# Loading the page-table registers at kernel start, with the page table fetched on the other DMA queue and the register loads placed between the start-up DMAs

A Trainium2 kernel in Tile, reviewed for correctness before it was run.

## The reference

~~~python
import math
import jax, jax.numpy as jnp
from jax import lax
import numpy as np
D_MODEL = 1024
BATCH = 1
SEQ = 256
DEPTH = 2
DEC_BATCH = 8
DEC_SEQ = 1
PAST_LEN = 256
PAGE_SIZE = 128
HEAD_DIM = 64
MIX_WIDTH = D_MODEL
A_HEADS = (MIX_WIDTH // 2) // HEAD_DIM
A_WIDTH = A_HEADS * HEAD_DIM
B_WIDTH = MIX_WIDTH - A_WIDTH
B_GROUPS = 4
B_GROUP_DIM = B_WIDTH // B_GROUPS
CHUNK = 128
MOBA_BLOCK = 256
MOBA_TOPK = 3
ROPE_THETA = 500000.0
ROPE_DIMS = HEAD_DIM // 4
C_HEADS = (MIX_WIDTH // 2) // HEAD_DIM
C_WIDTH = C_HEADS * HEAD_DIM
D_WIDTH = MIX_WIDTH - C_WIDTH
POOL_WINDOWS = (2, 4, 8, 16)
POOL_GROUPS = len(POOL_WINDOWS)
POOL_GROUP_DIM = D_WIDTH // POOL_GROUPS
POOL_STATE = max(POOL_WINDOWS) - 1
Q_BLOCK = 128
D_FF = ((8 * D_MODEL // 3 + 255) // 256) * 256
CONV_W = 3
EPS = 1e-6
kernel_name = "moba_gmlp_stickbreaking_pool_convffn_step"
def rmsnorm(x, g):
    xf = x.astype(jnp.float32)
    y = xf * lax.rsqrt(jnp.mean(xf * xf, axis=-1, keepdims=True) + EPS)
    return (y * g).astype(x.dtype)
def layer_norm(x, g):
    xf = x.astype(jnp.float32)
    mu = jnp.mean(xf, axis=-1, keepdims=True)
    xc = xf - mu
    y = xc * lax.rsqrt(jnp.mean(xc * xc, axis=-1, keepdims=True) + EPS)
    return (y * g).astype(x.dtype)
def rope_partial(x, pos):
    half = ROPE_DIMS // 2
    inv_freq = ROPE_THETA ** (-(jnp.arange(half, dtype=jnp.float32) * 2.0 / ROPE_DIMS))
    ang = pos.astype(jnp.float32)[:, None] * inv_freq[None, :]
    cos = jnp.cos(ang)[None, :, None, :]
    sin = jnp.sin(ang)[None, :, None, :]
    xf = x.astype(jnp.float32)
    x1, x2, rest = xf[..., :half], xf[..., half:ROPE_DIMS], xf[..., ROPE_DIMS:]
    out = jnp.concatenate([x1 * cos - x2 * sin, x2 * cos + x1 * sin, rest], axis=-1)
    return out.astype(x.dtype)
def gather_pages(cache, page_table):
    g = cache[page_table]
    db, npg, pg = g.shape[0], g.shape[1], g.shape[2]
    return g.reshape(db, npg * pg, *g.shape[3:])
def moba_attention(q, k, v, q_pos):
    B, Tq, H, dh = q.shape
    L = k.shape[1]
    nb = -(-L // MOBA_BLOCK)
    pad = nb * MOBA_BLOCK - L
    kb = jnp.pad(k, ((0, 0), (0, pad), (0, 0), (0, 0))).reshape(B, nb, MOBA_BLOCK, H, dh)
    vb = jnp.pad(v, ((0, 0), (0, pad), (0, 0), (0, 0))).reshape(B, nb, MOBA_BLOCK, H, dh)
    kmean = jnp.mean(kb.astype(jnp.float32), axis=2)
    topk = min(MOBA_TOPK, nb)
    qb = Q_BLOCK if Tq % Q_BLOCK == 0 else Tq
    nqb = Tq // qb
    qs = q.reshape(B, nqb, qb, H, dh).transpose(0, 1, 3, 2, 4).reshape(B * nqb, H, qb, dh)
    ps = q_pos.reshape(nqb, qb)
    bidx = jnp.repeat(jnp.arange(B, dtype=jnp.int32), nqb)
    jidx = jnp.tile(jnp.arange(nqb, dtype=jnp.int32), B)
    scale = HEAD_DIM ** -0.5
    blk_off = jnp.arange(MOBA_BLOCK, dtype=jnp.int32)
    def one(args):
        qh, bi, ji = args
        pos = ps[ji]
        kbh = kb[bi].transpose(2, 0, 1, 3)
        vbh = vb[bi].transpose(2, 0, 1, 3)
        own = pos // MOBA_BLOCK
        gate = jnp.einsum('hqd,nhd->hqn', qh.astype(jnp.float32), kmean[bi])
        past = jnp.arange(nb)[None, None, :] < own[None, :, None]
        gate = jnp.where(past, gate, -jnp.inf)
        _, top = lax.top_k(gate, topk)
        top_ok = jnp.arange(topk)[None, None, :] < own[None, :, None]
        sel = jnp.concatenate([top, jnp.broadcast_to(own[None, :, None], (H, qb, 1))], axis=-1)
        ok = jnp.concatenate([jnp.broadcast_to(top_ok, (H, qb, topk)), jnp.ones((H, qb, 1), bool)], axis=-1)
        ks = jax.vmap(lambda kh, ih: kh[ih])(kbh, sel)
        vs = jax.vmap(lambda vh, ih: vh[ih])(vbh, sel)
        kpos = sel[..., None] * MOBA_BLOCK + blk_off
        mask = ok[..., None] & (kpos <= pos[None, :, None, None])
        s = jnp.einsum('hqd,hqjsd->hqjs', qh, ks).astype(jnp.float32) * scale
        s = jnp.where(mask, s, -jnp.inf)
        p = jax.nn.softmax(s.reshape(H, qb, -1), axis=-1).reshape(s.shape)
        return jnp.einsum('hqjs,hqjsd->qhd', p.astype(vs.dtype), vs)
    out = lax.map(one, (qs, bidx, jidx))
    return out.reshape(B, Tq, H, dh)
def stick_breaking_attention(q, k, v, q_pos):
    B, Tq, H, dh = q.shape
    L = k.shape[1]
    qb = Q_BLOCK if Tq % Q_BLOCK == 0 else Tq
    nqb = Tq // qb
    qs = q.reshape(B, nqb, qb, H, dh).transpose(1, 0, 2, 3, 4)
    ps = q_pos.reshape(nqb, qb)
    kpos = jnp.arange(L, dtype=jnp.int32)
    scale = HEAD_DIM ** -0.5
    def one(args):
        qh, pos = args
        z = jnp.einsum('bqhd,bkhd->bhqk', qh, k).astype(jnp.float32) * scale
        before = kpos[None, :] < pos[:, None]
        log_keep = jnp.where(before, jax.nn.log_sigmoid(-z), 0.0)
        later = lax.cumsum(log_keep, axis=3, reverse=True) - log_keep
        w = jnp.where(before, jnp.exp(jax.nn.log_sigmoid(z) + later), 0.0)
        return jnp.einsum('bhqk,bkhd->bqhd', w.astype(v.dtype), v)
    out = lax.map(one, (qs, ps))
    return out.transpose(1, 0, 2, 3, 4).reshape(B, Tq, H, dh)
def spatial_gating(u, v, sgu_w, sgu_b):
    B, T, _ = v.shape
    c = min(T, CHUNK)
    nc = T // c
    w = jnp.tril(sgu_w[:, :c, :c])
    vg = v.reshape(B, nc, c, B_GROUPS, B_GROUP_DIM)
    f = jnp.einsum('gts,bnsgd->bntgd', w, vg) + sgu_b[:, :c].T[None, None, :, :, None]
    return u * f.reshape(B, T, B_WIDTH)
def pool_mixer(u_prev, u_new, pos, pool_w, pool_scale):
    B, T, _ = u_new.shape
    P = u_prev.shape[1]
    u_all = jnp.concatenate([u_prev, u_new], axis=1).astype(jnp.float32)
    cs = jnp.pad(jnp.cumsum(u_all, axis=1), ((0, 0), (1, 0), (0, 0)))
    end = cs[:, P + 1:P + 1 + T]
    parts = []
    for g, w in enumerate(POOL_WINDOWS):
        sl = slice(g * POOL_GROUP_DIM, (g + 1) * POOL_GROUP_DIM)
        start = cs[:, P + 1 - w:P + 1 - w + T, sl]
        cnt = jnp.minimum(pos + 1, w).astype(jnp.float32)[None, :, None]
        parts.append((end[..., sl] - start) / cnt)
    pooled = jnp.concatenate(parts, axis=-1) - u_new.astype(jnp.float32)
    pooled = pooled.astype(u_new.dtype).reshape(B, T, POOL_GROUPS, POOL_GROUP_DIM)
    mixed = jnp.einsum('btgc,gcd->btgd', pooled, pool_w).reshape(B, T, D_WIDTH)
    return mixed * pool_scale
def moba_gmlp_mixer(x, pos, past_kv, norm_g, w_in, sgu_gain, sgu_w, sgu_b, w_out):
    B, T, _ = x.shape
    h = rmsnorm(x, norm_g)
    z = h @ w_in
    q, k, v, bu, bv = jnp.split(z, [A_WIDTH, 2 * A_WIDTH, 3 * A_WIDTH, 3 * A_WIDTH + B_WIDTH], axis=-1)
    q = rope_partial(q.reshape(B, T, A_HEADS, HEAD_DIM), pos)
    k = rope_partial(k.reshape(B, T, A_HEADS, HEAD_DIM), pos)
    v = v.reshape(B, T, A_HEADS, HEAD_DIM)
    new_kv = jnp.stack([k, v], axis=2)
    if past_kv is None:
        k_all, v_all = k, v
    else:
        k_all = jnp.concatenate([past_kv[:, :, 0], k], axis=1)
        v_all = jnp.concatenate([past_kv[:, :, 1], v], axis=1)
    a = moba_attention(q, k_all, v_all, pos).reshape(B, T, A_WIDTH)
    bvn = layer_norm(jax.nn.gelu(bv), sgu_gain)
    b_out = spatial_gating(jax.nn.gelu(bu), bvn, sgu_w, sgu_b)
    y = jnp.concatenate([a, b_out], axis=-1) @ w_out
    return x + y, new_kv, bvn
def sb_pool_mixer(x, pos, past_kv, pool_prev, norm_g, w_in, pool_w, pool_scale, w_out):
    B, T, _ = x.shape
    h = rmsnorm(x, norm_g)
    z = h @ w_in
    q, k, v, u = jnp.split(z, [C_WIDTH, 2 * C_WIDTH, 3 * C_WIDTH], axis=-1)
    q = q.reshape(B, T, C_HEADS, HEAD_DIM)
    k = k.reshape(B, T, C_HEADS, HEAD_DIM)
    v = v.reshape(B, T, C_HEADS, HEAD_DIM)
    new_kv = jnp.stack([k, v], axis=2)
    if past_kv is None:
        k_all, v_all = k, v
    else:
        k_all = jnp.concatenate([past_kv[:, :, 0], k], axis=1)
        v_all = jnp.concatenate([past_kv[:, :, 1], v], axis=1)
    c_out = stick_breaking_attention(q, k_all, v_all, pos).reshape(B, T, C_WIDTH)
    d_out = pool_mixer(pool_prev, u, pos, pool_w, pool_scale)
    new_pool = jnp.concatenate([pool_prev, u], axis=1)[:, -POOL_STATE:]
    y = jnp.concatenate([c_out, d_out], axis=-1) @ w_out
    return x + y, new_kv, new_pool
def conv_ffn(x, prev, norm_g, w_gate, w_up, conv_w, conv_b, w_down):
    T = x.shape[1]
    h = rmsnorm(x, norm_g)
    g = h @ w_gate
    g_all = jnp.concatenate([prev, g], axis=1)
    gc = sum(conv_w[i] * g_all[:, i:i + T] for i in range(CONV_W)) + conv_b
    a = jax.nn.gelu(gc) * (h @ w_up)
    return x + a @ w_down, g_all[:, -(CONV_W - 1):]
def setup_inputs(seed: int = 0) -> dict:
    key = jax.random.key(seed)
    ks = jax.random.split(key, 32)
    f32 = jnp.float32
    nrm = lambda k, shape, s: jax.random.normal(k, shape, f32) * s
    n_pages = PAST_LEN // PAGE_SIZE
    n_used = DEC_BATCH * n_pages
    n_phys = n_used + n_used // 4
    perm = jax.random.permutation(ks[0], n_phys)
    page_table = perm[:n_used].reshape(DEC_BATCH, n_pages).astype(jnp.int32)
    in0 = 3 * A_WIDTH + 2 * B_WIDTH
    in1 = 3 * C_WIDTH + D_WIDTH
    return {
        "x_prompt": nrm(ks[1], (BATCH, SEQ, D_MODEL), 1.0),
        "x_sample": nrm(ks[2], (DEC_BATCH, DEC_SEQ, D_MODEL), 1.0),
        "cache_l0_kv": nrm(ks[3], (n_phys, PAGE_SIZE, 2, A_HEADS, HEAD_DIM), 1.0),
        "cache_l1_kv": nrm(ks[4], (n_phys, PAGE_SIZE, 2, C_HEADS, HEAD_DIM), 1.0),
        "page_table": page_table,
        "state_l1_pool": nrm(ks[5], (DEC_BATCH, POOL_STATE, D_WIDTH), 1.0),
        "state_ffn_conv": nrm(ks[6], (DEPTH, DEC_BATCH, CONV_W - 1, D_FF), 1.0),
        "l0_norm": 1.0 + nrm(ks[7], (D_MODEL,), 0.02),
        "l0_w_in": nrm(ks[8], (D_MODEL, in0), D_MODEL ** -0.5),
        "l0_sgu_gain": 1.0 + nrm(ks[9], (B_WIDTH,), 0.02),
        "l0_sgu_w": nrm(ks[10], (B_GROUPS, CHUNK, CHUNK), CHUNK ** -0.5),
        "l0_sgu_b": 1.0 + nrm(ks[11], (B_GROUPS, CHUNK), 0.1),
        "l0_w_out": nrm(ks[12], (MIX_WIDTH, D_MODEL), MIX_WIDTH ** -0.5),
        "l1_norm": 1.0 + nrm(ks[13], (D_MODEL,), 0.02),
        "l1_w_in": nrm(ks[14], (D_MODEL, in1), D_MODEL ** -0.5),
        "l1_pool_w": nrm(ks[15], (POOL_GROUPS, POOL_GROUP_DIM, POOL_GROUP_DIM), POOL_GROUP_DIM ** -0.5),
        "l1_pool_scale": 1.0 + nrm(ks[16], (D_WIDTH,), 0.1),
        "l1_w_out": nrm(ks[17], (MIX_WIDTH, D_MODEL), MIX_WIDTH ** -0.5),
        "ffn_norm": 1.0 + nrm(ks[18], (DEPTH, D_MODEL), 0.02),
        "ffn_w_gate": nrm(ks[19], (DEPTH, D_MODEL, D_FF), D_MODEL ** -0.5),
        "ffn_w_up": nrm(ks[20], (DEPTH, D_MODEL, D_FF), D_MODEL ** -0.5),
        "ffn_conv_w": nrm(ks[21], (DEPTH, CONV_W, D_FF), CONV_W ** -0.5),
        "ffn_conv_b": nrm(ks[22], (DEPTH, D_FF), 0.02),
        "ffn_w_down": nrm(ks[23], (DEPTH, D_FF, D_MODEL), D_FF ** -0.5),
        "final_norm": 1.0 + nrm(ks[24], (D_MODEL,), 0.02),
    }
def reference(x_prompt, x_sample, cache_l0_kv, cache_l1_kv, page_table, state_l1_pool, state_ffn_conv,
              l0_norm, l0_w_in, l0_sgu_gain, l0_sgu_w, l0_sgu_b, l0_w_out,
              l1_norm, l1_w_in, l1_pool_w, l1_pool_scale, l1_w_out,
              ffn_norm, ffn_w_gate, ffn_w_up, ffn_conv_w, ffn_conv_b, ffn_w_down, final_norm):
    pos_p = jnp.arange(SEQ, dtype=jnp.int32)
    pos_s = PAST_LEN + jnp.arange(DEC_SEQ, dtype=jnp.int32)
    past0 = gather_pages(cache_l0_kv, page_table)
    past1 = gather_pages(cache_l1_kv, page_table)
    bp = x_prompt.shape[0]
    pool_zero = jnp.zeros((bp, POOL_STATE, D_WIDTH), x_prompt.dtype)
    conv_zero = jnp.zeros((bp, CONV_W - 1, D_FF), x_prompt.dtype)
    xp, xs = x_prompt, x_sample
    conv_p, conv_s = [], []
    for layer in range(DEPTH):
        if layer % 2 == 0:
            xp, kv0_p, _ = moba_gmlp_mixer(xp, pos_p, None, l0_norm, l0_w_in, l0_sgu_gain, l0_sgu_w, l0_sgu_b, l0_w_out)
            xs, kv0_s, sgu_v_s = moba_gmlp_mixer(xs, pos_s, past0, l0_norm, l0_w_in, l0_sgu_gain, l0_sgu_w, l0_sgu_b, l0_w_out)
        else:
            xp, kv1_p, pool_p = sb_pool_mixer(xp, pos_p, None, pool_zero, l1_norm, l1_w_in, l1_pool_w, l1_pool_scale, l1_w_out)
            xs, kv1_s, pool_s = sb_pool_mixer(xs, pos_s, past1, state_l1_pool, l1_norm, l1_w_in, l1_pool_w, l1_pool_scale, l1_w_out)
        xp, cp = conv_ffn(xp, conv_zero, ffn_norm[layer], ffn_w_gate[layer], ffn_w_up[layer], ffn_conv_w[layer], ffn_conv_b[layer], ffn_w_down[layer])
        xs, cs = conv_ffn(xs, state_ffn_conv[layer], ffn_norm[layer], ffn_w_gate[layer], ffn_w_up[layer], ffn_conv_w[layer], ffn_conv_b[layer], ffn_w_down[layer])
        conv_p.append(cp)
        conv_s.append(cs)
    y_prompt = rmsnorm(xp, final_norm)
    y_sample = rmsnorm(xs, final_norm)
    ffn_conv_p = jnp.stack(conv_p, axis=0)
    ffn_conv_s = jnp.stack(conv_s, axis=0)
    return (y_prompt, y_sample, kv0_p, kv0_s, sgu_v_s, kv1_p, kv1_s, pool_p, pool_s, ffn_conv_p, ffn_conv_s)
_drawn_inputs = setup_inputs
def setup_inputs(seed=0):
    import zlib
    import numpy as np
    out = dict(_drawn_inputs(seed))
    spreads = {}
    factors = {'l0_sgu_gain': 2.974, 'l1_norm': 2.681, 'ffn_conv_b': 4.341, 'final_norm': 2.851}
    for name, (base, spread) in spreads.items():
        noise = np.random.default_rng([zlib.crc32(name.encode()), seed]).standard_normal(out[name].shape)
        drawn = base * np.exp(spread * noise) if base else spread * noise
        out[name] = __import__('jax').numpy.asarray(drawn.astype(out[name].dtype))
    for name, factor in factors.items():
        out[name] = (out[name] * factor).astype(out[name].dtype)
    return out
~~~

## The kernel before

This version passed the check below.

Parts that the change does not touch are left out, as marked.

~~~python
from contextlib import ExitStack
import numpy as np
import concourse.bass as bass
import concourse.tile as tile
from concourse import mybir
from concourse._compat import with_exitstack
F32 = mybir.dt.float32
F32R = mybir.dt.float32r
BF16 = mybir.dt.bfloat16
I32 = mybir.dt.int32
AF = mybir.ActivationFunctionType
ALU = mybir.AluOpType
AX = mybir.AxisListType
PSUM = bass.MemoryType.PSUM
P = 128
D = 1024
KD = D // P
SEQ = 256
NS = 8
T = SEQ + NS
HD = 64
NH = 8
PAST = 256
PAGE = 128
NPG = PAST // PAGE
NPHYS = 20
DFF = 2816
NF = DFF // P
EPS = 1e-6
MMB = 4
KQ = 5
WARM = 18
TW = 272
TF = 64
TG = ((0, TF), (TF, T))
YD = ((0, 0, 8), (1, 0, 3), (1, 6, 8), (1, 3, 6))
NEG = -1e30
SCALE = HD ** -0.5
POOLW = (2, 4, 8, 16)
NST = 15
def _split_order(ms, ks, group):
    half = len(ks) // 2
    out = []
    head, rest = ms[:group], ms[group:]
# ... lines 45 to 50 left out
def _phases():
# ... lines 52 to 60 left out
    ph = []
    for l, ins in enumerate((in0, in1)):
        ph.append((f"in{l}", _split_order(ins, k8, 4) if l else q0 + [(m, k) for m in in0[4:] for k in k8]))
        ph.append((f"out{l}", _split_order(m8, kb, 4)))
        ph.append((f"ff{l}", _split_order(ff, k8, 4)))
        ph.append((f"dn{l}", [(m, k) for m in m8 for k in kf]))
    return ph
_PHASES = _phases()
_NB = sum(len(o) for _, o in _PHASES)
C8 = 6
_CHUNKS = [8] * C8 + [16] * ((_NB - 8 * C8) // 16)
assert sum(_CHUNKS) == _NB
_COLS = {"in0": {"q": 0, "k": 4, "v": 8, "bu": 12, "bv": 16}, "in1": {"q": 0, "k": 4, "v": 8, "u": 12}}
def _pack_weights(w_in0, w_out0, w_in1, w_out1, gate, up, down):
# ... lines 75 to 77 left out
    mats = {"in0": w_in0, "out0": w_out0, "in1": w_in1, "out1": w_out1}
    for l in range(2):
        mats[f"g{l}"], mats[f"u{l}"], mats[f"dn{l}"] = gate[l], up[l], down[l]
    base, kts, parts, n = {}, {}, [], 0
    for name, w in mats.items():
        b, kts[name] = blocks(w)
        base[name] = n
        parts.append(b)
        n += b.shape[0]
    allb = np.concatenate(parts)
    idx = []
    for ph, order in _PHASES:
        for (n_, t), k in order:
            if ph in _COLS:
                name, m = ph, _COLS[ph][n_] + t
            elif ph.startswith("ff"):
                name, m = n_ + ph[2], t
            else:
                name, m = ph, t
            idx.append(base[name] + m * kts[name] + k)
    out, o = [], 0
    for c in _CHUNKS:
        out.append(allb[np.array(idx[o:o + c])].transpose(1, 0, 2).reshape(-1))
        o += c
    return out
_FIRST = [((0, 2), (0, 1)), ((2, 4), (1, 1)), ((4, 8), (1, 2)), ((8, 12), (2, 3)), ((12, 16), (3, 4)), ((0, 0), (4, 5)), ((0, 0), (5, 8))]
def _first_cols(i):
    (b, e), (m, n) = _FIRST[i]
    return (KD if i == 0 else 0), (e - b) * P, (n - m) * T
def _pack_first(gain, x, chunks):
    w = np.concatenate([c.reshape(P, -1) for c in chunks[:2]], 1)
    rows = []
    for i, ((b, e), (m, n)) in enumerate(_FIRST):
        rows.append(np.concatenate(([gain] if i == 0 else []) + [w[:, b * P:e * P], x[:, m:n].reshape(P, -1)], 1).reshape(-1))
    return np.concatenate(rows)
_VEC = {}
def _vec_layout():
    o = 0
    for n, w in (("n1", 8), ("f0", 8), ("f1", 8), ("fin", 8), ("sg", 4), ("ps", 4),
                 ("cw", 2 * 3 * NF), ("cb", 2 * NF), ("w00", 4), ("b00", 4)):
        _VEC[n] = (o, w)
        o += w
    return o
_NVEC = _vec_layout()
_CST = {}
def _consts():
    f = np.float32
    parts = []
    def add(name, a):
        full = np.zeros((P, a.shape[1]), f)
        full[: a.shape[0]] = a
        _CST[name] = (sum(x.shape[1] for x in parts), a.shape[1])
        parts.append(full)
    half = 8
    inv = (f(500000.0) ** (-(np.arange(half, dtype=f) * f(2.0) / f(16)))).astype(f)
    pos = np.concatenate([np.arange(SEQ), np.full(NS, PAST)]).astype(f)
    ang = (pos[None, :] * inv[:, None]).astype(f)
    c, s = np.cos(ang.astype(np.float64)).astype(f), np.sin(ang.astype(np.float64)).astype(f)
    C, S = np.ones((P, T), f), np.zeros((P, T), f)
    for b in (0, 64):
        C[b:b + 8], C[b + 8:b + 16] = c, c
        S[b:b + 8], S[b + 8:b + 16] = -s, s
    r = np.arange(P)
    global _ROPE, _EDGE
    _EDGE = np.zeros((P, 384), f)
    _EDGE[r[1:], r[1:]], _EDGE[r, 2 * P + r] = 1, 1
    _ROPE = np.ascontiguousarray(np.concatenate([C, S], 1))
    add("ident", np.eye(P, dtype=f))
    add("m0", np.where(r[None, :] > r[:, None], f(NEG), f(0)).astype(f))
    g32, h32 = r // 32, r % 32
    used = (h32 < 2 * NS)[:, None]
    ts = np.arange(4 * NS)[None, :]
    add("sm", (used & (g32[:, None] == ts // NS) & (h32[:, None] // 2 == ts % NS)).astype(f))
    add("hs", (used & (h32[:, None] % 2 == r[None, :] // HD)).astype(f))
    add("icnt", np.concatenate([np.tile((f(1) / np.minimum(np.arange(16) + 1, w).astype(f))[None, :], (P, 1)) for w in POOLW], 1))
    return np.ascontiguousarray(np.concatenate(parts, 1))
_CST_ARR = _consts()
_INS = [
    ("w", ((_NB - 16) * P * P,)), ("xw", (P * (KD + 16 * P + KD * T),)), ("x", (P, KD * T)), ("vec", (P, _NVEC)), ("cst", _CST_ARR.shape), ("rope", (P, 2 * T)), ("edge", (P, 384)),
    ("kt0", (NPHYS, P, 512)), ("vp0", (NPHYS, P, 512)), ("kt1", (NPHYS, P, 512)), ("vp1", (NPHYS, P, 512)),
    ("cstate", (P, 2 * NF * 2 * NS)), ("pstate", (P, 4 * NS * 16)),
    ("sguw", (P, 512)), ("sgub", (P, 512)), ("poolw", (P, 512)),
]
_OUTS = [
    ("y", (P * KD * T,)), ("k0", (P, 4, T)), ("v0", (P, 4, T)), ("bvn", (P, 4, NS)),
    ("k1", (P, 4, T)), ("v1", (P, 4, T)), ("poolp", (P, 4, NST)), ("pools", (P, 4, NS, 16)),
    ("cv0", (P, NF, 10)), ("cv1", (P, NF, 10)), ("cs0", (P, NF, NS)), ("cs1", (P, NF, NS)),
]
@with_exitstack
def tile_decoder_step(ctx: ExitStack, tc: tile.TileContext, a):
    nc = tc.nc
    v, s, g = nc.vector, nc.scalar, nc.gpsimd
    fixed = [False]
    class TensorE:
        @staticmethod
        def keep(i):
            return tc.keep_in_program_order(i) if fixed[0] else i
        def matmul(self, *x, **k):
            return self.keep(nc.tensor.matmul(*x, **k))
        def transpose(self, *x, **k):
            return self.keep(nc.tensor.transpose(*x, **k))
    pe = TensorE()
    con = ctx.enter_context(tc.tile_pool(name="con", bufs=1))
    rawp = ctx.enter_context(tc.tile_pool(name="rawp", bufs=3))
    wsp = ctx.enter_context(tc.tile_pool(name="wsp", bufs=4))
    up = ctx.enter_context(tc.tile_pool(name="up", bufs=24))
    pp = ctx.enter_context(tc.tile_pool(name="pp", bufs=6))
    sm = ctx.enter_context(tc.tile_pool(name="sm", bufs=3))
    psm = ctx.enter_context(tc.tile_pool(name="psm", bufs=MMB, space=PSUM))
    psa = ctx.enter_context(tc.tile_pool(name="psa", bufs=8 - MMB, space=PSUM))
    def f4(name, shape=(P, 4, T), dt=F32):
        return up.tile(list(shape), dt, tag="u", name=name)
    def mv(name):
        return [f4(f"{name}_{x}", (P, 4, TW), F32R) for x in "hl"]
    def hl(tiles, k):
        return tiles[k // 4][0][:, k % 4, :T], tiles[k // 4][1][:, k % 4, :T]
    def at(name):
        return psa.tile([P, 512], F32, tag="at", name=name)
    X = con.tile([P, KD, T], F32, name="X")
    VEC = con.tile([P, _NVEC], F32, name="VEC")
    CST = con.tile([P, _CST_ARR.shape[1]], F32, name="CST")
    PT = con.tile([1, NS * NPG], I32, name="PT")
    con.tile([P, 24], F32, name="room")
    CSTATE = con.tile([P, 2, 2, NF, NS], F32, name="CSTATE")
    C0 = con.tile([P, 2, NF, NS], F32, name="C0")
    PALL = con.tile([P, 4, NS, 16], F32, name="PALL")
    def mmb(name):
        return psm.tile([P, 512], F32, tag="mm", name=name)
    def vec(n):
        o, w = _VEC[n]
        return VEC[:, o:o + w]
    def cst(n):
        o, w = _CST[n]
        return CST[:, o:o + w]
    chunk_of, off = {}, 0
    coff = []
    for ci, c in enumerate(_CHUNKS):
        coff.append(off)
        for t in range(off // 8, (off + c) // 8):
            chunk_of[t] = ci
        off += c
    NT = _NB // 8
    raws, splits = {}, {}
    def late(dst, src):
        tc.keep_in_program_order(nc.sync.dma_start(dst, src))
    def wtiles(tt):
        return [wsp.tile([P, 8 * P], F32R, tag=f"w{x}", name=f"w{x}{tt}") for x in "hl"]
    def raw(ci):
        if ci not in raws:
            n = _CHUNKS[ci] * P
            r = f4(f"raw{ci}", (P, n)) if ci < C8 else rawp.tile([P, n], F32, tag="raw", name=f"raw{ci}")
            o = (coff[ci] - 16) * P * P
            raws[ci] = r
            src = a["w"][o:o + P * n].rearrange("(p f) -> p f", p=P)
            for e in range(0, n, n // 2 if ci == 2 else n):
                d = slice(e, e + (n // 2 if ci == 2 else n))
                late(r[:, d], src[:, d])
        return raws[ci]
    LOOK = 3
    pos = [0]
    def split(t):
        for tt in range(len(splits), min(t + (2 if t == 3 else LOOK), NT - 1) + 1):
            ci = chunk_of[tt]
            for c in range(ci, min(ci + 3, len(_CHUNKS))):
                raw(c)
            o = (tt * 8 - coff[ci]) * P
            src = raws[ci][:, o:o + 8 * P]
            h, l = splits[tt] = wtiles(tt)
            s.activation(h, src, AF.Copy)
            v.tensor_tensor(l, src, h.bitcast(F32), ALU.subtract)
        return splits[t]
    spare = (32, 40)
    four = []
    def run(order, rhs, evac, hooks=None):
        hooks = sorted((hooks or {}).items())
        n = 0
        seen, left, ps = {}, {}, {}
        for m, k in order:
            left[m] = left.get(m, 0) + 1
        for m, k in order:
            i = pos[0]
            pos[0] += 1
            h, l = split(i // 8)
            c = (i % 8) * P
            if m not in ps:
                ps[m] = at(f"mm{i}") if i in spare else psm.tile([P, 512], F32, tag="mm", name=f"mm{i}")
                first = True
            else:
                first = False
            left[m] -= 1
            o = ps[m][:, :T]
            xh, xl = rhs(m, k)
            pe.matmul(o, h[:, c:c + P], xh, start=first, stop=False)
            if i < 4 * KD:
                four.append((o, h[:, c:c + P], l[:, c:c + P], xh, xl, m if left[m] == 0 else None))
                if len(four) == 4:
                    if i == 3:
                        turns = ((2, 0), (2, 1), (4, 0), (4, 1), (4, 2), (4, 3), (2, 2), (2, 3))
                    else:
                        turns = [(x, f) for x in ((4, 2) if i // 4 in (KQ - 1, KQ + 1, KQ + 2) else (2, 4)) for f in range(4)]
                    for j, (x, f) in enumerate(turns):
                        b, wh, wl, xh, xl, d = four[f]
                        pe.matmul(b, wl if x == 2 else wh, xh if x == 2 else xl, start=False, stop=d is not None and j > 3)
                    for b, _, _, _, _, d in four:
                        if d is not None:
                            evac(d, b)
                    four.clear()
            else:
                pe.matmul(o, h[:, c:c + P], xl, start=False, stop=False)
                pe.matmul(o, l[:, c:c + P], xh, start=False, stop=left[m] == 0)
                if left[m] == 0:
                    evac(m, o)
            n += 1
            while hooks and n >= round(8 * (hooks[0][0] + 1)):
                for f in hooks.pop(0)[1]:
                    f()
    orders = dict(_PHASES)
    regs = []
    def page_regs(n):
        for i in range(len(regs), len(regs) + n):
            regs.append(nc.sync.value_load(PT[0:1, i:i + 1], min_val=0, max_val=NPHYS - 1))
    CS = f4("ropecs", (P, 2, T))
    first, o = [], 0
    for i in range(len(_FIRST)):
        g_, w_, x_ = _first_cols(i)
        n = g_ + w_ + x_
        r = f4(f"xw{i}", (P, n))
        tc.keep_in_program_order((s if i == 1 else nc.sync).dma_start(r, a["xw"][o:o + P * n].rearrange("(p f) -> p f", p=P)))
        o += P * n
        first.append((r[:, :g_], r[:, g_:g_ + w_], r[:, g_ + w_:].rearrange("p (m t) -> p m t", t=T)))
        if i == 5:
            raw(2)
    for c in (3, 4, 5):
        raw(c)
    late(PT, a["pt"])
    late(CS, a["rope"].rearrange("p (c t) -> p c t", c=2))
    raw(6)
    late(CST, a["cst"])
    raw(7)
    late(VEC, a["vec"])
    GAIN = first[0][0]
    xin = [x[:, i, :] for _, _, x in first for i in range(x.shape[1])]
    tc.keep_in_program_order(s.preload_act_table_set("natural_log_exp_and_others"))
    warm = nc.const_aps.tensor(1.0, [P, 256], BF16)
    pw = at("warm")
    for i in range(WARM):
        tc.keep_in_program_order(pe.matmul(pw[:, :256], warm[:, :P], warm, start=i == 0, stop=i == WARM - 1))
    ident = cst("ident")
    ones = con.tile([P, P], F32, name="ones")
    v.memset(ones, 1.0)
    onesr = con.tile([P, P], F32R, name="onesr")
    g.tensor_copy(onesr, ones)
    epst = con.tile([P, 1], F32, name="epst")
    v.memset(epst, EPS)
    def operand_tile(dst, m, src, gain, pin=False):
        h, l = dst[0][:, m % 4, :T], dst[1][:, m % 4, :T]
        i = s.activation(h, src, AF.Copy, scale=gain)
        j = v.scalar_tensor_tensor(l, src, gain, h.bitcast(F32), ALU.mult, ALU.subtract)
        if pin:
            tc.keep_in_program_order(i)
            tc.keep_in_program_order(j)
    class Norm:
        def __init__(self, name, two=False):
            self.name, self.two, self.last = name, two, []
            self.acc = None
            self.seeded = False
        def seed(self, x):
            self.acc, self.seeded = x, True
        def add(self, m, src=None):
            q = sm.tile([P, T], F32, tag="sq", name=f"sq_{self.name}{m}")
            i = s.activation(q, X[:, m, :] if src is None else src, AF.Square)
            if src is not None:
                tc.keep_in_program_order(i)
            if m == KD - 1 and self.two:
                self.last.append(q)
            elif self.acc is None:
                self.acc = q
            elif m == (0 if self.seeded else 1):
                n = sm.tile([P, T], F32, tag="acc", name=f"acc_{self.name}", bufs=2)
                g.tensor_tensor(n, self.acc, q, ALU.add)
                self.acc = n
            else:
                g.tensor_tensor(self.acc, self.acc, q, ALU.add)
        def finish(self, pin=False, cut=False, inv=False):
            if not cut:
                return rstd_of([self.acc] + self.last, 1.0 / D, self.name, pin, eps=not self.seeded)
            return rstd_of(cut_sum(self.acc, self.name), 1.0 / D, self.name, pin, w=onesr, inv=inv)
    def cut_sum(x, name):
        h, l = [sm.tile([P, T], F32R, tag="rz", name=f"acc{c}_{name}", bufs=4) for c in "hl"]
        s.activation(h, x, AF.Copy)
        g.tensor_tensor(l, x, h.bitcast(F32), ALU.subtract)
        return [h, l]
    def rstd_of(parts, scale, name, pin=False, bank=None, w=None, inv=False, eps=True):
        p = (bank or at)(f"ns_{name}")
        for i, x in enumerate(parts):
            mm = pe.matmul(p[:, :T], ones if w is None else w, x, start=i == 0, stop=i == len(parts) - 1)
            if pin:
                tc.keep_in_program_order(mm)
        R = sm.tile([P, T], F32, tag="R", name=f"R_{name}", bufs=2)
        if inv:
            L = sm.tile([P, T], F32, tag="rinv", name=f"L_{name}", bufs=1)
            s.activation(L, p[:, :T], AF.Ln, bias=epst, scale=scale)
            s.activation(R, L, AF.Exp, scale=-0.5)
            last[0] = s.activation(L, L, AF.Exp, scale=0.5)
            return R, L
        s.activation(R, p[:, :T], AF.Ln, bias=epst if eps else 0.0, scale=scale)
        last[0] = s.activation(R, R, AF.Exp, scale=-0.5)
        return R
    last = [None]
    def behind(i, j):
        tc.add_manual_dep(i.ins, j.ins.name, mybir.DependencyInfo(mybir.DependencyClass.NoSync, mybir.DependencyReason.DATA), reason="order")
    def halves(h, l, src, pin=False):
        i = s.activation(h, src, AF.Copy)
        if pin:
            tc.keep_in_program_order(i)
        v.tensor_tensor(l, src, h.bitcast(F32), ALU.subtract)
    def page_list(cache, name):
        tiles, todo = [], []
        def load(i):
            if i >= len(regs):
                page_regs(1)
            if i % NPG == 0:
                tiles.append(f4(f"{name}_{i}", (P, NPG, 512)))
            late(tiles[i // NPG][:, i % NPG, :], cache[bass.ds(regs[i], 1), :, :].rearrange("o p f -> (o p) f"))
        return tiles, [lambda i=i: load(i) for i in range(NS * NPG)]
    def drip_of(todo, n):
        def f():
            for _ in range(min(n, len(todo))):
                todo.pop(0)()
        return f
    def sample_z(name):
        qz = f4(f"qz_{name}", (P, 4, NS, 32))
        g.memset(qz, 0.0)
        return qz
    def sample_q(qz, q4, copy):
        flat = qz.rearrange("p t s c -> p t (s c)")
        for c in range(2):
            b = 64 * c
            copy(flat[b:b + 64, :, c::34], q4[b:b + 64, :, SEQ:T])
        return qz
    def sample_score(ps, qz, kt, seqs):
        for sq in seqs:
            for t in range(4):
                pe.matmul(ps[32 * t:32 * t + 32, :PAST].rearrange("p (g k) -> p g k", g=NPG), qz[:, t, sq, :],
                          kt[sq][:, :, t * P:(t + 1) * P], start=sq == 0, stop=sq == NS - 1, skip_group_check=True)
    def to_pz(src, fn):
        for pg in range(NPG):
            x = src[:, pg * P:(pg + 1) * P].rearrange("p (t x) -> p t x", x=32)[:, :, :2 * NS].rearrange("p t (s c) -> p t s c", c=2)
            for gr in range(2):
                s.activation(PZ[:, pg, 4 * gr:4 * gr + 4, NH * gr:NH * gr + NH].rearrange("p s (t c) -> p t s c", c=2), x[:, :, 4 * gr:4 * gr + 4], fn)
    def sample_av(st, pz, vtiles, name):
        pv = at(f"pv_{name}")
        for gr in range(2):
            for pg in range(NPG):
                for j in range(4):
                    sq = 4 * gr + j
                    pe.matmul(pv[32 * j:32 * j + 32, :], pz[:, pg, sq, :], vtiles[sq][:, pg, :],
                              start=gr + pg == 0, stop=gr + pg == NPG, skip_group_check=True)
        s.activation(st["msk"], pv, AF.Copy)
    def sample_out(msk, name):
        out = []
        ps = [at(f"po_{name}{r}") for r in range(2)]
        for t in range(4):
            for r, po in enumerate(ps):
                o, a0 = (HF - 2) * t, r * HF
                pe.transpose(po[:, o:o + HF], msk[a0:a0 + HF, t * P:(t + 1) * P], ident[a0:a0 + HF, a0:a0 + HF])
        for r, po in enumerate(ps):
            for c in range(2):
                out.append((64 * c, r, po[64 * c:64 * c + 64, c:c + 4 * HF:NH].rearrange("p (t s g) -> p t s g", t=4, s=2)[:, :, :, 0:2]))
        return out
    def of_half(x, r):
        return x.rearrange("p t (g r s) -> p t r s g", g=2, r=2)[:, :, r]
    PZ = con.tile([P, NPG, NS, 32], F32, name="PZ")
    g.memset(PZ, 0.0)
    qz0 = sample_z("l0")
    HF = P // 2
    def turn(blocks, name, bank=None):
        ps = [(bank or at)(f"{name}_{r}") for r in range(2)]
        for i, x in enumerate(blocks):
            for r, p in enumerate(ps):
                a0 = r * HF
                pe.transpose(p[:, i * HF:(i + 1) * HF], x[a0:a0 + HF, :], ident[a0:a0 + HF, a0:a0 + HF])
        return ps
    def v_turn(vt, src, ts, name, bank=None, e=None):
        n = len(ts)
        ps = turn([src[:, t, kb * P:(kb + 1) * P] for kb in range(2) for t in ts], f"vtp_{name}{ts[0]}", bank)
        for r, p in enumerate(ps):
            d, x = vt.rearrange("p b (t r d) -> p b t r d", r=2, d=HF)[:, :, ts[0]:ts[0] + n, r, :], p[:, :2 * n * HF].rearrange("p (b t d) -> p b t d", b=2, t=n)
            v.tensor_copy(d, x) if (e[r] if isinstance(e, tuple) else e) is v else s.activation(d, x, AF.Copy)
    def p_turn(dst, ws, name, pin=False, e=None):
        ps = turn([w[:, i * P:(i + 1) * P] for w in ws for i in range(3)], name)
        for r, p in enumerate(ps):
            d, x = dst.rearrange("p h (i r d) -> p (h i) r d", r=2, d=HF)[:, :, r, :], p[:, :6 * HF].rearrange("p (x d) -> p x d", d=HF)
            i = v.tensor_copy(d, x) if e is v else s.activation(d, x, AF.Copy)
            if pin:
                tc.keep_in_program_order(i)
    def av(pav, vt, w, h):
        o = pav[64 * (h % 2):64 * (h % 2) + 64, :SEQ]
        pe.matmul(o, vt[:, 0, h * HD:(h + 1) * HD], w[:, :SEQ], start=True, stop=False)
        pe.matmul(o[:, P:], vt[:, 1, h * HD:(h + 1) * HD], w[:, SEQ:], start=False, stop=True)
    def gelu_set():
        tc.keep_in_program_order(s.preload_act_table_set("gelu_apprx_tanh_and_others"))
    def sigmoid_set():
        tc.keep_in_program_order(s.preload_act_table_set("sigmoid_and_others"))
    def lnexp():
        tc.keep_in_program_order(s.preload_act_table_set("natural_log_exp_and_others"))
    class Hooks(dict):
        def at(self, n, f, *args):
            self.setdefault(n, []).append(lambda: f(*args))
    def conv_prep(l):
        cw = vec("cw")
        w = lambda i: cw[:, (l * 3 + i) * NF:(l * 3 + i + 1) * NF].unsqueeze(2).to_broadcast([P, NF, NS])
        t = sm.tile([P, NF, NS], F32, tag="cprep", name=f"cprep{l}", bufs=1)
        g.tensor_tensor(C0[:, l], CSTATE[:, l, 0], w(0), ALU.mult)
        g.tensor_tensor(t, CSTATE[:, l, 1], w(1), ALU.mult)
        g.tensor_tensor(C0[:, l], C0[:, l], t, ALU.add)
        nc.sync.dma_start(a[f"cs{l}"], CSTATE[:, l, 1])
    def ffn(l, xg, R, down_evac, hooks=None):
        cw, cb = vec("cw"), vec("cb")
        wc = lambda i, j: cw[:, (l * 3 + i) * NF + j:(l * 3 + i) * NF + j + 1]
        cvo = sm.tile([P, NF, 10], F32, tag="cvo", name=f"cvo{l}", bufs=1)
        act = [mv(f"a{l}_{i}") for i in range((NF + 3) // 4)]
        half = {}
        def evac(m, o):
            n, j = m
            if n == "g":
                wk = f4(f"wk{l}_{j}", (P, 2, T))
                C = wk[:, 0, :]
                G = wk[:, 1, :]
                i = v.tensor_tensor(G, o, R, ALU.mult)
                if j < 1:
                    tc.keep_in_program_order(i)
                s.activation(C, G, AF.Identity, scale=wc(2, j), bias=cb[:, l * NF + j:l * NF + j + 1])
                v.scalar_tensor_tensor(C[:, 1:SEQ], G[:, 0:SEQ - 1], wc(1, j), C[:, 1:SEQ], ALU.mult, ALU.add)
                v.scalar_tensor_tensor(C[:, 2:SEQ], G[:, 0:SEQ - 2], wc(0, j), C[:, 2:SEQ], ALU.mult, ALU.add)
                v.tensor_tensor(C[:, SEQ:T], C[:, SEQ:T], C0[:, l, j, :], ALU.add)
                s.activation(cvo[:, j, :], G[:, SEQ - 2:T], AF.Copy)
                s.activation(C, C, AF.Gelu_apprx_tanh)
                half[j] = wk
            else:
                wk = half.pop(j)
                C, A = wk[:, 0, :], wk[:, 1, :]
                v.tensor_tensor(A, o, C, ALU.mult)
                halves(*hl(act, j), A)
        run(orders[f"ff{l}"], lambda m, k: hl(xg, k), evac)
        nc.sync.dma_start(a[f"cv{l}"], cvo)
        lnexp()
        run(orders[f"dn{l}"], lambda m, k: hl(act, k), down_evac, hooks)
    def residual(gain, name, operand=True, R=None, plain=False):
        xg = [mv(f"xg_{name}{i}") for i in range(2)] if operand else None
        nrm = Norm(name, not operand)
        def evac(m, o):
            m = m[1]
            if R is not None and not plain:
                z = sm.tile([P, T], F32, tag="rz", name=f"z_{name}{m}", bufs=4)
                v.tensor_tensor(z, o, R, ALU.mult)
                o = z
            if plain and m == KD - 1:
                end(o)
                return
            v.tensor_tensor(X[:, m, :], X[:, m, :], o, ALU.add)
            if operand:
                operand_tile(xg[m // 4], m, X[:, m, :], gain[:, m:m + 1])
            nrm.add(m)
# ... lines 542 to 601 left out
    def norm0():
        R = nrm.finish(pin=True)
        R0.append(R)
        v.tensor_tensor(rope[:, 0, :], CS[:, 0, :], R, ALU.mult)
        v.scalar_tensor_tensor(rope[:, 2, :], CS[:, 1, :], SCALE, R, ALU.mult, ALU.mult)
# ... lines 607 to 609 left out
    maskb0 = con.tile([P, 384], BF16, name="maskb0")
# ... lines 611 to 617 left out
    def in0_evac(m, o):
        n, t = m
        if not R0:
            held.append((m, o))
            return
        if n in "qk":
            d = (q4 if n == "q" else k4)[:, t, :]
            z = sm.tile([P, T], F32, tag="rz", name=f"rz_{n}{t}", bufs=4)
# ... lines 626 to 649 left out
    def s_soft(h, ps):
        st = sm.tile([P, 4], F32, tag="st", name=f"st0_{h}")
        pr = pp.tile([P, 384], F32, tag="p", name=f"p0_{h}")
# ... lines 653 to 670 left out
    def sm_soft():
        own = sm.tile([P, 4, 32], F32, tag="own", name="own", bufs=1)
# ... lines 673 to 679 left out
        st = sm.tile([P, 2], F32, tag="sts", name="sts", bufs=1)
        v.tensor_reduce(st[:, 0:1], pS[:, :L1], AX.X, ALU.max, negate=True)
        pr = pp.tile([P, L1], F32, tag="p", name="psamp")
# ... lines 683 to 685 left out
        ow = sm.tile([P, 4 * NS], F32, tag="ow", name="ow", bufs=1)
        v.tensor_scalar(ow, cst("sm"), pr[:, PAST:L1], None, ALU.mult)
        st0["ps"], st0["ow"] = pr, ow
    def sm_tr():
# ... lines 690 to 696 left out
        ob = sm.tile([P, 4, NS], F32, tag="ob", name="ob", bufs=1)
# ... lines 698 to 700 left out
    def sm_out():
        osam = sm.tile([P, 4, NS], F32, tag="osam", name="osam", bufs=1)
# ... lines 703 to 708 left out
    def sgu_load():
        late(sguc[:, 0], a["sguw"].rearrange("p (g t) -> p g t", t=P))
        late(sguc[:, 1], a["sgub"].rearrange("p (g t) -> p g t", t=P))
    def sgu_mask():
        tril = sm.tile([P, P], F32, tag="tril", name="tril", bufs=1)
# ... lines 714 to 716 left out
    def sum4(e, t4, name):
        acc = sm.tile([P, T], F32, tag="acc", name=name, bufs=2)
# ... lines 719 to 729 left out
    def gm_var():
# ... lines 731 to 733 left out
        mu = sm.tile([P, T], F32, tag="sq", name="mu")
# ... lines 735 to 739 left out
    def gm_norm():
# ... lines 741 to 743 left out
        bvn = sm.tile([P, 4, NS], F32, tag="bvn", name="bvn", bufs=1)
        g.tensor_copy(bvn, bv4[:, :, SEQ:T])
        nc.sync.dma_start(a["bvn"], bvn)
        st0["vgt"] = f4("vgt", (P, 2, 512))
    def gm_tr():
# ... lines 749 to 762 left out
    def gm_gelu():
        i = s.preload_act_table_set("gelu_apprx_tanh_and_others")
        tc.keep_in_program_order(i)
        behind(i, last[0])
        tc.keep_in_program_order(s.activation(bu4, bu4, AF.Gelu_apprx_tanh))
    hk = Hooks()
# ... lines 769 to 775 left out
    def late_x(m):
        late(X[:, m:m + 2, :], a["x"].rearrange("p (m t) -> p m t", t=T)[:, m:m + 2, :])
    for n in range(8):
        blk(32 + 8 * n, drip_of(kload, 2))
# ... lines 780 to 798 left out
    blk(141, gm_gelu)
    blk(143, lambda: nc.sync.dma_start(a["k0"], k4))
    blk(144, gm_tr)
    blk(144, s_tr, 2)
# ... lines 803 to 807 left out
    run(orders["in0"], pick(xg), in0_evac, hk)
    nc.sync.dma_start(a["v0"], v4)
    hk = Hooks()
    blk(4, sm_out)
# ... lines 812 to 814 left out
    blk(24, lnexp)
    late(CSTATE, a["cstate"].rearrange("p (l i j s) -> p l i j s", l=2, i=2, j=NF))
    for l in range(2):
        conv_prep(l)
# ... lines 819 to 821 left out
    R = nrm.finish(cut=True)
# ... lines 823 to 829 left out
    ffn(0, xg, R, evac, hk)
    late(PALL, a["pstate"].rearrange("p (g s i) -> p g s i", g=4, s=NS))
    xg = xg1
    q4, k4, v4 = f4("q4b"), f4("k4b"), f4("v4b")
    vt = f4("vt1", (P, 2, 512))
    catA, catB = mv("catA1"), mv("catB1")
    pw = f4("pw", (P, 4, P))
    late(pw, a["poolw"].rearrange("p (g d) -> p g d", d=P))
    plp = sm.tile([P, 4, NST], F32, tag="plp", name="plp", bufs=1)
    icnt = cst("icnt").rearrange("p (g i) -> p g i", g=4)
    st1 = {}
    qz1 = sample_z("l1")
    def norm1():
        nonlocal R
        R = nrm1.finish(cut=True)
        sigmoid_set()
    edge = f4("edge", (P, 384))
    late(edge, a["edge"])
    keeps = [con.tile([P, 385], F32, name=f"keep{i}") for i in range(2)]
    for z in keeps:
# ... lines 850 to 858 left out
    def stick_all(w, z):
        n = PAST
        keep = pp.tile([P, n], F32, tag="p", name="keep_s")
# ... lines 862 to 865 left out
    def z_qk(t):
# ... lines 867 to 872 left out
        for i, ps in enumerate(pss):
            w = st1["w", 2 * t + i] = pp.tile([P, 384], F32, tag="p", name=f"w1_{2 * t + i}")
# ... lines 875 to 885 left out
    def zs_score():
        ps = at("sc1")
        sample_score(ps, sample_q(qz1, q4, v.tensor_copy), ktiles, range(NS))
        w = st1["zs"] = pp.tile([P, PAST], F32, tag="p", name="zs")
# ... lines 890 to 896 left out
    def zs_out():
        osam = sm.tile([P, 4, NS], F32, tag="osam", name="osam1", bufs=1)
# ... lines 899 to 901 left out
    PW = 16
    U, A, B = [f4(f"pool{x}", (P, 4, PW + SEQ)) for x in "uab"]
# ... lines 904 to 909 left out
    def pool_sum():
        g.tensor_copy(plp, U[:, :, PW + SEQ - NST:])
        src = U
        for t, W in enumerate(POOLW):
# ... lines 914 to 917 left out
            hd = sm.tile([P, 16], F32, tag="hd", name=f"hd{t}", bufs=2)
            v.tensor_tensor(hd[:, :W], src[:, t, PW:PW + W], icnt[:, t, :W], ALU.mult)
            v.tensor_tensor(pl[:, t, :W], hd[:, :W], U[:, t, PW:PW + W], ALU.subtract)
            ss = sm.tile([P, NS], F32, tag="ss", name=f"ss{t}", bufs=2)
# ... lines 922 to 949 left out
    for t, b in enumerate((93, 105, 117)):
        blk(b, z_tr, t)
    blk(84, late, a["poolp"], plp)
    blk(84, late, a["pools"], PALL)
    blk(112, late, a["k1"], k4)
    for i, b in enumerate((62, 66, 70, 76)):
        blk(b, pool_mix, i)
# ... lines 957 to 963 left out
    for t in range(4):
        blk(11, z_av, t)
    blk(12, late, a["v1"], v4)
    xg, nrm, evac = residual(vec("f1"), "f1")
    run(orders["out1"], pick([catA, catB]), evac, hk)
    fixed[0] = False
    R, RI = nrm.finish(cut=True, inv=True)
    gelu_set()
    _, nrm, evac = residual(vec("fin"), "fin", operand=False, R=R, plain=True)
    def over_r(m):
        if m == 0:
            E = sm.tile([P, T], F32, tag="rz", name="eps_r", bufs=4)
# ... lines 976 to 981 left out
    HV = [slice(*c) for c in TG]
# ... lines 983 to 1004 left out
    Y = []
    for i, (h, m, e) in enumerate(YD):
# ... lines 1007 to 1009 left out
        keep((g if i == 2 else v).tensor_tensor(y, X[:, m:e, HV[h]], w.unsqueeze(1).to_broadcast([P, e - m, n]), ALU.mult))
        Y.append(y)
    for i, (h, m, e) in enumerate(YD):
        keep((s if i == 2 else nc.sync).dma_start(out[h][:, m:e, :], Y[i]))
def _lay(inp):
    f = {n: np.asarray(x) for n, x in inp.items()}
    x = np.concatenate([f["x_prompt"].reshape(SEQ, D), f["x_sample"].reshape(NS, D)])
    col = lambda w: w.reshape(-1, P).T
    kt = lambda c: c[:, :, 0].reshape(NPHYS, P, 4, P).transpose(0, 3, 2, 1).reshape(NPHYS, P, 512)
    vecs = {"n1": col(f["l1_norm"]), "f0": col(f["ffn_norm"][0]), "f1": col(f["ffn_norm"][1]),
            "fin": col(f["final_norm"]), "sg": col(f["l0_sgu_gain"]), "ps": col(f["l1_pool_scale"]),
            "cw": col(f["ffn_conv_w"].reshape(-1)), "cb": col(f["ffn_conv_b"].reshape(-1)),
            "w00": np.tile(f["l0_sgu_w"][:, 0, 0][None, :], (P, 1)), "b00": np.tile(f["l0_sgu_b"][:, 0][None, :], (P, 1))}
    ws = _pack_weights(f["l0_w_in"], f["l0_w_out"], f["l1_w_in"], f["l1_w_out"], f["ffn_w_gate"], f["ffn_w_up"], f["ffn_w_down"])
    xt = x.T.reshape(KD, P, T).transpose(1, 0, 2)
    return {
# ... lines 1026 to 1031 left out
        "edge": _EDGE,
        "kt0": kt(f["cache_l0_kv"]), "vp0": f["cache_l0_kv"][:, :, 1].reshape(NPHYS, P, 512),
        "kt1": kt(f["cache_l1_kv"]), "vp1": f["cache_l1_kv"][:, :, 1].reshape(NPHYS, P, 512),
        "pt": f["page_table"].reshape(1, NS * NPG),
        "cstate": f["state_ffn_conv"].reshape(2, NS, 2, NF, P).transpose(4, 0, 2, 3, 1).reshape(P, -1),
        "pstate": np.pad(f["state_l1_pool"].reshape(NS, NST, 4, P).transpose(3, 2, 0, 1), ((0, 0), (0, 0), (0, 0), (0, 1))).reshape(P, -1),
        "sguw": f["l0_sgu_w"].transpose(2, 0, 1).reshape(P, 512),
        "sgub": np.tile(f["l0_sgu_b"].reshape(1, 512), (P, 1)),
        "poolw": f["l1_pool_w"].transpose(1, 0, 2).reshape(P, 512),
    }
def kernel(**inputs):
# ... lines 1043 to 1047 left out
    for n, arr in lay.items():
        arr = np.ascontiguousarray(arr)
        arrays["in_" + n] = arr
        aps[n] = nc.dram_tensor("in_" + n, arr.shape, mybir.dt.from_np(arr.dtype), kind="ExternalInput").ap()
    for n, shape in _OUTS:
        aps[n] = nc.dram_tensor("out_" + n, shape, F32, kind="ExternalOutput").ap()
# ... lines 1054 to 1068 left out
    for l in range(2):
        cv = o[f"cv{l}"].transpose(2, 1, 0).reshape(10, DFF)
        cs = o[f"cs{l}"].transpose(2, 1, 0).reshape(NS, DFF)
        cvp.append(cv[None, 0:2])
        cvs.append(np.stack([cs, cv[2:10]], 1))
    out = (y[None, :SEQ], y[SEQ:, None], kv0p, kv0s, bvn, kv1p, kv1s, poolp, pools, np.stack(cvp), np.stack(cvs))
    return tuple(np.ascontiguousarray(z) for z in out)
~~~

## The change

The change takes the page-index register loads out of the KV-page streaming path. The page table `PT` is fetched early through the ScalarE queue, and all sixteen indices are then loaded into SP registers in batches placed between the start-up DMAs. Each batch is tied by an ordering edge to the DMA most recently issued through `late`. Later page loads can therefore issue without first waiting on a register load.

~~~diff
--- before.py
+++ after.py
@@ -217,10 +217,13 @@
             chunk_of[t] = ci
         off += c
     NT = _NB // 8
     raws, splits = {}, {}
+    issued = [None]
     def late(dst, src):
-        tc.keep_in_program_order(nc.sync.dma_start(dst, src))
+        issued[0] = tc.keep_in_program_order(nc.sync.dma_start(dst, src))
+    def behind(i, j):
+        tc.add_manual_dep(i.ins, j.ins.name, mybir.DependencyInfo(mybir.DependencyClass.NoSync, mybir.DependencyReason.DATA), reason="order")
     def wtiles(tt):
         return [wsp.tile([P, 8 * P], F32R, tag=f"w{x}", name=f"w{x}{tt}") for x in "hl"]
     def raw(ci):
         if ci not in raws:
@@ -293,10 +296,13 @@
                     f()
     orders = dict(_PHASES)
     regs = []
     def page_regs(n):
-        for i in range(len(regs), len(regs) + n):
-            regs.append(nc.sync.value_load(PT[0:1, i:i + 1], min_val=0, max_val=NPHYS - 1))
+        i = len(regs)
+        loads, vals = nc.values_load_multi_w_load_instructions(PT[0:1, i:i + n], [mybir.EngineType.SP], min_val=0, max_val=NPHYS - 1)
+        for x in loads:
+            behind(x, issued[0])
+        regs.extend(vals)
     CS = f4("ropecs", (P, 2, T))
     first, o = [], 0
     for i in range(len(_FIRST)):
         g_, w_, x_ = _first_cols(i)
@@ -306,16 +312,22 @@
         o += P * n
         first.append((r[:, :g_], r[:, g_:g_ + w_], r[:, g_ + w_:].rearrange("p (m t) -> p m t", t=T)))
         if i == 5:
             raw(2)
+    tc.keep_in_program_order(s.dma_start(PT, a["pt"]))
     for c in (3, 4, 5):
         raw(c)
-    late(PT, a["pt"])
+    page_regs(2)
     late(CS, a["rope"].rearrange("p (c t) -> p c t", c=2))
+    page_regs(2)
     raw(6)
+    page_regs(2)
     late(CST, a["cst"])
+    page_regs(2)
     raw(7)
+    page_regs(2)
     late(VEC, a["vec"])
+    page_regs(6)
     GAIN = first[0][0]
     xin = [x[:, i, :] for _, _, x in first for i in range(x.shape[1])]
     tc.keep_in_program_order(s.preload_act_table_set("natural_log_exp_and_others"))
     warm = nc.const_aps.tensor(1.0, [P, 256], BF16)
@@ -383,20 +395,16 @@
         s.activation(R, p[:, :T], AF.Ln, bias=epst if eps else 0.0, scale=scale)
         last[0] = s.activation(R, R, AF.Exp, scale=-0.5)
         return R
     last = [None]
-    def behind(i, j):
-        tc.add_manual_dep(i.ins, j.ins.name, mybir.DependencyInfo(mybir.DependencyClass.NoSync, mybir.DependencyReason.DATA), reason="order")
     def halves(h, l, src, pin=False):
         i = s.activation(h, src, AF.Copy)
         if pin:
             tc.keep_in_program_order(i)
         v.tensor_tensor(l, src, h.bitcast(F32), ALU.subtract)
     def page_list(cache, name):
         tiles, todo = [], []
         def load(i):
-            if i >= len(regs):
-                page_regs(1)
             if i % NPG == 0:
                 tiles.append(f4(f"{name}_{i}", (P, NPG, 512)))
             late(tiles[i // NPG][:, i % NPG, :], cache[bass.ds(regs[i], 1), :, :].rearrange("o p f -> (o p) f"))
         return tiles, [lambda i=i: load(i) for i in range(NS * NPG)]
~~~

## The check

The check is the build for the chip, then a run in the instruction-level simulator with its race detector on. The run must end, and the outputs must be finite and agree with the reference within bounds. The ways it can end:

A. it passes
B. a data race: two accesses to the same memory (SBUF, PSUM or DRAM) that nothing orders, a PSUM bank conflict among them
C. a semaphore race: a wait that different increments can meet, or an increment or clear that is not ordered with a wait and can change what the wait sees
D. deadlock or hang: instructions wait on each other for ever, whether the build finds the cycle, the simulator stops, or the run times out
E. NaN or inf turns up in an output or on the way
F. wrong values: finite, but they differ from the reference by more than the check allows
G. a read of memory that was never written or still holds another tile's data, or an access out of bounds
H. the build refuses the kernel: no space, an operand or instruction that the hardware rules do not allow, or a check of the builder such as low-precision accumulation
I. the chip stops the program with an error

## The review, before the run

**Counts and indices.** `NS * NPG` is 8·2 = 16. The new calls are `page_regs(2)` five times and `page_regs(6)` once, which also gives 16. Each call starts at `i = len(regs)` and extends `regs` by `n`, so the slices run `PT[0:1, 0:2]` to `PT[0:1, 10:16]`. The last ends exactly at the tile's width, `[1, NS * NPG]`. `load(i)` uses `regs[i]` for i in 0..15 on every cache, so removing `if i >= len(regs)` leaves no missing index. A further `page_regs` call in the omitted lines would run past 16. The visible code has none.

**PT: writer and readers.** The only writer is `s.dma_start(PT, a["pt"])`. The readers are the SP register loads. The write is traced before the loads, and Tile sees the access on `PT`, so it emits the cross-engine wait. The whole `[1, 16]` tile is written by one DMA, so no unwritten byte is read. `PT` lives in `con` with `bufs=1` and is never reused.

**Deadlock.** SP now waits early for a transfer issued by ACT. Ahead of that DMA, ACT's kept instructions hold only the `xw1` load, which needs nothing from SP. The table preload and the weight splits are traced later. SP's wait therefore ends without any later SP instruction. The edges from `behind(x, issued[0])` point from each load to a DMA traced earlier (raw 5, rope, raw 6, CST, raw 7, VEC), so they form no cycle. They are NoSync edges and add no semaphore wait.

**Null or stale `issued[0]`.** The first `page_regs` follows `raw(3)`, `raw(4)` and `raw(5)`, each of which goes through `late`, so the holder is filled. This relies on `keep_in_program_order` returning its instruction. `TensorE.keep` already returns that value as the matmul's result, which agrees.

**Register ordering.** The loads are not pinned, so where the next `late` DMA's own pin does not hold it, a load may slide behind the next start-up DMA. That is harmless, because the consumers are the page DMAs, the first of them hooked from `blk(32 + 8 * n, ...)`. The old `value_load` was not pinned either, so the register dependence was already needed and held. The distance from load to use is now much longer.

**Register pressure.** The old code also kept all 16 values in `regs` for reuse by the later caches. The peak number of long-lived values is the same; only their lifetimes begin earlier. The values are loaded for SP only, and `late` issues on `nc.sync`, so the engine matches.

**Semaphores and DMA queues.** One small DMA moves from SP to ACT. ACT already issues `xw1` in the same stretch and one output DMA, so mixed queues are not new.

**Buffers.** No tile is added and no `u` or `rawp` first write changes order: raw 2 to 7, `CS` and the page tiles appear in the same sequence. PSUM and the matmul groups are untouched.

**Closure scope.** `behind` moves above its first use and remains visible to `gm_gelu`. Its body is unchanged.

**Numerics and addresses.** The same indices reach `bass.ds(regs[i], 1)` in order, with the same 0..19 bounds, so the fetched pages are the same.

**Least trusted place.** This is `nc.values_load_multi_w_load_instructions(...)`. The result must be a flat list of instruction handles carrying `.ins` plus values in column order. The builder must also accept six at once within SP's registers. The name and the unpacking fit this, and a mismatch would most likely stop the build.

Chances: A 80%, B 2%, C 2%, D 4%, E 1%, F 2%, G 2%, H 6%, I 1%.

Forecast: A

## The result

The version passed the check.

## An earlier try

An earlier version of this change deadlocked:

~~~text
DeadlockException: Deadlock detected!
  line 1061, in kernel: with tile.TileContext(nc, schedule_with_timeline_sim=True) as tc:
~~~

From that version to this one:

~~~diff
--- before.py
+++ after.py
@@ -212,20 +212,23 @@
     chunk_of, off = {}, 0
     coff = []
     for ci, c in enumerate(_CHUNKS):
         coff.append(off)
         for t in range(off // 8, (off + c) // 8):
             chunk_of[t] = ci
         off += c
     NT = _NB // 8
     raws, splits = {}, {}
+    issued = [None]
     def late(dst, src):
-        tc.keep_in_program_order(nc.sync.dma_start(dst, src))
+        issued[0] = tc.keep_in_program_order(nc.sync.dma_start(dst, src))
+    def behind(i, j):
+        tc.add_manual_dep(i.ins, j.ins.name, mybir.DependencyInfo(mybir.DependencyClass.NoSync, mybir.DependencyReason.DATA), reason="order")
     def wtiles(tt):
         return [wsp.tile([P, 8 * P], F32R, tag=f"w{x}", name=f"w{x}{tt}") for x in "hl"]
     def raw(ci):
         if ci not in raws:
             n = _CHUNKS[ci] * P
             r = f4(f"raw{ci}", (P, n)) if ci < C8 else rawp.tile([P, n], F32, tag="raw", name=f"raw{ci}")
             o = (coff[ci] - 16) * P * P
             raws[ci] = r
             src = a["w"][o:o + P * n].rearrange("(p f) -> p f", p=P)
@@ -291,19 +294,19 @@
             while hooks and n >= round(8 * (hooks[0][0] + 1)):
                 for f in hooks.pop(0)[1]:
                     f()
     orders = dict(_PHASES)
     regs = []
     def page_regs(n):
         i = len(regs)
         loads, vals = nc.values_load_multi_w_load_instructions(PT[0:1, i:i + n], [mybir.EngineType.SP], min_val=0, max_val=NPHYS - 1)
         for x in loads:
-            tc.keep_in_program_order(x)
+            behind(x, issued[0])
         regs.extend(vals)
     CS = f4("ropecs", (P, 2, T))
     first, o = [], 0
     for i in range(len(_FIRST)):
         g_, w_, x_ = _first_cols(i)
         n = g_ + w_ + x_
         r = f4(f"xw{i}", (P, n))
         tc.keep_in_program_order((s if i == 1 else nc.sync).dma_start(r, a["xw"][o:o + P * n].rearrange("(p f) -> p f", p=P)))
         o += P * n
@@ -387,20 +390,18 @@
             L = sm.tile([P, T], F32, tag="rinv", name=f"L_{name}", bufs=1)
             s.activation(L, p[:, :T], AF.Ln, bias=epst, scale=scale)
             s.activation(R, L, AF.Exp, scale=-0.5)
             last[0] = s.activation(L, L, AF.Exp, scale=0.5)
             return R, L
         s.activation(R, p[:, :T], AF.Ln, bias=epst if eps else 0.0, scale=scale)
         last[0] = s.activation(R, R, AF.Exp, scale=-0.5)
         return R
     last = [None]
-    def behind(i, j):
-        tc.add_manual_dep(i.ins, j.ins.name, mybir.DependencyInfo(mybir.DependencyClass.NoSync, mybir.DependencyReason.DATA), reason="order")
     def halves(h, l, src, pin=False):
         i = s.activation(h, src, AF.Copy)
         if pin:
             tc.keep_in_program_order(i)
         v.tensor_tensor(l, src, h.bitcast(F32), ALU.subtract)
     def page_list(cache, name):
         tiles, todo = [], []
         def load(i):
             if i % NPG == 0:
~~~

## Which parts matter

Each of these was run through the same check:

- the change without its part at lines 297 to 298 (from `for i in range(len(regs), len(regs) + n):`) of the kernel before: passed the check
- the change without its part at lines 310 to 318 (from `for c in (3, 4, 5):`) of the kernel before: was refused by the build ("IndexError: list index out of range /   line 488, in <lambda>: self.setdefault(n, []).append(lambda: f(*args)) /   line 408, in f: todo.pop(0)()")

## Why

The risk in this change is the SP queue. A register load on SP now waits at start-up for a transfer issued by another queue, while pinned DMAs stand around it.

**PT's transfer against the loads.** In code order the holder comes first: `tc.keep_in_program_order(s.dma_start(PT, a["pt"]))` stands before every `page_regs` call. The waiters are the SP loads of `PT[0:1, i:i + n]`. Tile sees one write and later reads of the same tile, so it orders them.

In code order, the only earlier pinned DMA on ScalarE is the `xw1` load. That load reads DRAM and needs nothing from SP. Each wait therefore points back to earlier code.

**Slots at start-up.** `up` has 24 slots. By the end of this stretch the code first writes seven `xw` tiles, raw 2 to 5, and `CS`, which makes 12. Raw 6 and raw 7 take two of `rawp`'s three. None of these DMAs waits for an earlier tile's release.

**How the loads are placed.** This is where the earlier try decides. It used `tc.keep_in_program_order(x)` on each load and ended in `DeadlockException: Deadlock detected!` at the `tile.TileContext` line, so the build found it. The effective difference from that version is `behind(x, issued[0])` in place of the pin. Pinning the loads is thus necessary to that deadlock.

The edge in the passing version ties each load only to the `late` DMA traced just before its batch. The anchors are raw 5, rope, raw 6, CST, raw 7 and VEC. As a NoSync edge it carries no semaphore wait. Where a load stands among the start-up DMAs costs nothing in correctness, since the first use of a value is the page DMA with `bass.ds(regs[i], 1)`.

The deadlock message names no waiter and no holder. Which instruction waited for which is not settled.

**The edge and the batched call are not needed to pass this check.** Without the part at lines 297 to 298, the old body with `value_load` ran under the same early calls. It had no edge to a DMA and it passed. What the batched call and `behind` change is therefore, as far as the runs show, how the loads are issued and where they stand in the schedule. No run shows whether that placement is faster.

**Count of values.** Five calls of two and one of six give 16, which is `NS * NPG`. The fallback `if i >= len(regs):` is gone, so these calls are the only source of values. The run without lines 310 to 318 shows this: the list stays empty and the build stops with `IndexError: list index out of range` under `todo.pop(0)()`. By the code, one batch too few would leave the last pages without values; this was not run.

**Anchor.** `issued[0]` starts as `None`. It is filled because `raw(2)` to `raw(5)` go through `late` before the first batch. A batch placed before any `late` would make `behind` read `.ins` of `None`; this was not run.

## On a chip

The register loads now follow soon after the `PT` transfer on the ScalarE queue, so on a chip they rest on the full completion wait. The Trainium skill's page "DMA: Bandwidth & Descriptors" says that for a DMA issued from SP or ACT only the full count of 16 means the data has landed. Whether the earlier loads save any time on a chip is shown by nothing here.

## The review in hindsight

The forecast was right. Two steps carried it: the count to 16 with the fallback removed, and the ordering of `PT`'s write on ScalarE before the SP loads, with only the `xw1` DMA ahead of it. The failed run without the early calls confirms that, with the fallback removed, nothing else fills the list.

One right step had more behind it than the review said. The review wrote that "a load may slide behind the next start-up DMA. That is harmless", and the pass agrees. The earlier try shows that pinning the same loads deadlocks the build, so leaving them unpinned mattered. The deadlock paragraph checked the edges that this version has, which is what the forecast needed; what a pin would have done was outside it.

It named `nc.values_load_multi_w_load_instructions(...)` as the place deserving least trust. That was a fair doubt, but the call was accepted, and the version with the old load body passed too. The ordering device on the loads was the more delicate choice.

## What to carry to other kernels

When register loads move between pinned DMAs, check how they are ordered as well as what they read: here pinning them made the build deadlock, while a NoSync edge to one earlier DMA, or no such edge at all, passed. When a lazy fallback is removed, count the eager calls against the highest index used, because nothing fills the gap afterwards. If a load must wait for a DMA on another queue, trace what stands ahead of that DMA in its own queue.
